# A change to a kernel

A Trainium2 kernel in raw Bass. Each change is traced through the code before it is run; then its result is given, and at the end why.

## The inputs

From the reference program:

~~~python
D_MODEL = 1024
BATCH = 1
SEQ = 512
DEPTH = 2
CTX_LEN = 256
GRID_W = 64
EPS = 1e-6
D_CONV = 512
CONV_WIDTH = 31
GLA_HEADS = 4
GLA_DK = 64
GLA_DV = 128
GLA_QK = GLA_HEADS * GLA_DK
GLA_V = GLA_HEADS * GLA_DV
GLA_RANK = 16
GLA_GATE_NORM = 16.0
GLA_CHUNK = 64
ATT_HEADS = 8
ATT_KV_HEADS = 2
ATT_GROUP = ATT_HEADS // ATT_KV_HEADS
ATT_HD = 64
ATT_Q = ATT_HEADS * ATT_HD
ATT_KV = ATT_KV_HEADS * ATT_HD
ATT_BLOCK = 128
ROPE_AXIS_DIM = ATT_HD // 2
ROPE_THETA = 10000.0
IN_SPLITS = (D_CONV, D_CONV, D_CONV,
             GLA_QK, GLA_QK, GLA_V, GLA_V, GLA_RANK, GLA_RANK,
             ATT_Q, ATT_KV, ATT_KV, ATT_Q,
             D_MODEL, D_MODEL, D_MODEL)
N_IN = sum(IN_SPLITS)
D_INNER = 2 * D_MODEL
D_MLSTM = D_INNER // 2
D_RET = D_INNER - D_MLSTM
N_HEADS_MLSTM = 4
N_HEADS_RET = 4
HD_M = D_MLSTM // N_HEADS_MLSTM
HD_R = D_RET // N_HEADS_RET
CONV_K = 4
CHUNK = 64
ROPE_BASE = 10000.0
D_IN_PROJ = 5 * D_MLSTM + 2 * N_HEADS_MLSTM + 4 * D_RET
def setup_inputs(seed=0):
    out = dict(first_inputs(seed))
    for name, value in second_inputs(seed + 1).items():
        if name != "x":
            out[name + "_2"] = value
    return out
def setup_inputs(seed=0):
    import zlib
    import numpy as np
    out = dict(_drawn_inputs(seed))
    spreads = {}
    factors = {'c_ctx': 2.73,
     'norm_g': 8.0,
     'b_mod': 6.256,
     'b_in': 8.0,
     'conv_dw_b': 8.0,
     'conv_ln_g': 8.0,
     'conv_ln_b': 8.0,
     'gla_b_gate': 7.698,
     'gla_norm_g': 8.0,
     'q_norm_g': 8.0,
     'k_norm_g': 8.0,
     'norm_g_2': 6.852,
     'conv_b_2': 190.577,
     'b_igate_2': 64.0,
     'gn_m_2': 60.093,
     'gn_r_2': 38.239,
     'final_g_2': 22.253}
    for name, (base, spread) in spreads.items():
        noise = np.random.default_rng([zlib.crc32(name.encode()), seed]).standard_normal(out[name].shape)
        drawn = base * np.exp(spread * noise) if base else spread * noise
        out[name] = jnp.asarray(drawn.astype(out[name].dtype))
    for name, factor in factors.items():
        out[name] = (out[name] * factor).astype(out[name].dtype)
    return out
~~~

## The kernel

This version passes the check below. Parts that the changes do not touch are left out, as marked.

~~~python
from contextlib import ExitStack
from itertools import chain
import numpy as np
import concourse.bass as bass
from concourse import mybir
F32 = mybir.dt.float32
I32 = mybir.dt.int32
ALU = mybir.AluOpType
ACT = mybir.ActivationFunctionType
AX = mybir.AxisListType
P = 128
D = 1024
KD = D // P
TC, TX = 256, 512
T = TC + TX
DEPTH = 2
EPS = 1e-6
HALF_PI = float(np.pi / 2)
C_VAL, C_GLU, C_CGATE, C_GQ, C_GK, C_GV, C_GG, C_LR, C_AQ, C_AK, C_AV, C_AG, C_M = (
    0, 512, 1024, 1536, 1792, 2048, 2560, 3072, 3104, 3616, 3744, 3872, 4384)
TAPS, PAD = 31, 15
GLA_CHUNK = 64
RANK = 16
C_MI, C_RQ = 5120, 5128
HEADS2, HD2, TAPS2 = 4, 256, 4
CH = 128
# ... lines 27 to 33 stand in the diff
    i = np.arange(P)
    c[:, K_ID:K_ID + P] = np.eye(P)
    c[:, K_HALF:K_HALF + P] = (i[:, None] // 64 == i[None] // 64) / 64.0
# ... lines 37 to 61 left out
    rope = np.stack([np.cos(ang), np.sin(ang)], 1).astype(np.float32)
    return c, m, rope
def mod_groups(l, a):
    todo = ([(0, g) for g in range(8, 12)] if l == 0 else []) + [(l + 1, g) for g in range(12)]
    n = len(todo) // 4
# ... lines 67 to 81 stand in the diff
            yield [("values", n, c)]
        yield [("turn", n, NCH - 1)]
# ... lines 84 to 95 left out
class Counts:
    def __init__(self, nc, ctx, known):
        self.nc, self.ctx, self.known, self.at, self.sems = nc, ctx, known, {}, {}
    def sem(self, name):
        if name not in self.sems:
            self.sems[name] = self.ctx.enter_context(self.nc.semaphore(name))
        return self.sems[name]
    def mark(self, key, name, count):
        assert key not in self.at, key
        self.at[key] = (name, count)
    def reached(self, key):
        if self.known is None:
            return self.sem("draft"), 1
        name, count = self.known[key]
        return self.sem(name), count
class Lane:
    def __init__(self, counts, eng, who):
        self.m, self.eng, self.who, self.name, self.n = counts, eng, who, None, {}
    def stage(self, name):
        self.name = f"{self.who}_{name}"
        self.n.setdefault(self.name, 0)
    def tell(self, key=None):
        self.n[self.name] += 1
        if key is not None:
            self.m.mark(key, self.name, self.n[self.name])
        return self.m.sem(self.name), 1
    def link(self, ins, key=None):
        ins.then_inc(*self.tell(key))
        self.eng.wait_ge(self.m.sem(self.name), self.n[self.name])
def write_program(nc, I, out, known):
    with ExitStack() as ctx:
        def sb(name, shape, dt=F32):
            return ctx.enter_context(nc.sbuf_tensor(name, shape, dt))
        m = Counts(nc, ctx, known)
        at = m.reached
        const = sb("const", [P, K_END])
        xT = sb("xT", [P, KD, T])
        hT = sb("hT", [P, KD, T])
        RING, SLOT = 4, 2048
        wring = sb("wring", [P, RING, SLOT])
        NSET = 7
        FIRST_SETS, LATER_SETS = [6, 0], [1, 2, 3, 4, 5]
        cols = sb("cols", [P, NSET, P])
        cT = sb("cT", [P, 24])
        modT = sb("modT", [P, 2, 24, 2])
        posi = sb("posi", [P, TX], I32)
        gsT = sb("gsT", [P, KD, 2])
        rstd = sb("rstd", [P, T])
        rope = sb("rope", [P, 2, TX])
# ... lines 145 to 147 left out
        arena = sb("arena", [P, A0 + A1 + A2])
        def cut(at, *shape):
            n = int(np.prod(shape))
            v = arena[:, at:at + n]
            if len(shape) == 2:
                v = v.rearrange("p (a b) -> p a b", b=shape[1])
            elif len(shape) == 3:
                v = v.rearrange("p (a b c) -> p a b c", b=shape[1], c=shape[2])
            return v, at + n
        res, _ = cut(0, 12, T)
# ... lines 158 to 174 left out
        gscan = sb("gscan", [P, T])
# ... lines 176 to 184 left out
        UO = {"c": 0, "x": TC + 2 * PAD}
        cg, _ = cut(A0 + A1, 4, T)
# ... lines 187 to 190 left out
        md, o = cut(A0 + 20 * T, 2, 512)
        assert o <= A0 + A1 + A2, o
        md_first, _ = cut(A0 + 15 * T, 2, 512)
        xin, _ = cut(A0, 6, D)
# ... lines 195 to 206 stand in the diff
        NM, o = cut(o, 260)
        HN, o = cut(o, 256)
        KW, o = cut(o, 256)
        C2, o = cut(o, 2, 260)
        UBs, o = cut(o, TX)
        rI, o = cut(o, TX)
        rF, o = cut(o, TX)
        rM, o = cut(o, TX)
# ... lines 215 to 228 stand in the diff
        ones = const[:, K_ONE:K_ONE + P]
        block = ctx.enter_context(nc.Block())
# ... lines 231 to 236 stand in the diff
        def set1(l):
            return [(I["norm_g"][l], 0, 8), (I["b_mod"][l], 8, 24),
# ... lines 239 to 253 left out
        def col(s, r):
            return cols[:, s, r:r + 1]
        @block.tensor
        def _(eng):
# ... lines 258 to 260 left out
            def claim(*banks):
                for b in banks:
                    if b in last_on:
                        eng.wait_ge(*at(("free", last_on.pop(b))))
            def next_bank(ring, key):
                turn_of[ring] += 1
                b = rings[0][ring][turn_of[ring] % len(rings[0][ring])]
                if b in last_on:
                    eng.wait_ge(*at(("free", last_on[b])))
# ... lines 270 to 272 left out
            def job(ring, key, mms):
                mms(bank[next_bank(ring, key)]).then_inc(*pe.tell(("full", key)))
            def weights(view, K, C, parts=None):
                n = len(plan)
                slot = wring[:, n % RING, 0:K * C].rearrange("p (k c) -> p k c", c=C)
# ... lines 278 to 281 left out
            def used(key):
                plan[-1][1] = key
            def wv(t, c0, C):
                return t[:, c0:c0 + C].rearrange("(k p) c -> p k c", p=P)
            def acc(parts):
                def mms(out):
                    for i, (o_, a, b_) in enumerate(parts):
                        last = eng.matmul(o_(out), a, b_, start=(i == 0), stop=(i == len(parts) - 1))
                    return last
                return mms
            def project(key, w, c, src, K, sg, ring="A", M=P):
                t0, n = SEG[sg]
                job(ring, key, acc([(lambda o_: o_[0:M, 0:n], w[:, k, c:c + M], src[:, k, t0:t0 + n])
                                    for k in range(K)]))
# ... lines 296 to 333 left out
            eng.wait_ge(*at("first rows in"))
# ... lines 335 to 357 left out
            def mod_finish(L, g):
                ncol = 2 if L < 2 else 1
                eng.wait_ge(*at(("mod summed", L, g)))
                i = mod_no[0] % 2
                mod_no[0] += 1
# ... lines 363 to 369 stand in the diff
            mod_no = [0]
            def square_sum(L, k):
                for i, sg in enumerate(["x", "c"] if L < 2 else ["x"]):
                    t0, n = SEG[sg]
                    eng.wait_ge(*at(("squares", L, sg, k)))
                    mm = eng.matmul(bank[4 + i][:, 0:n], ones, hT[:, k, t0:t0 + n], start=(k == 0), stop=(k == KD - 1))
                    mm.then_inc(*pe.tell(("ss", L, sg, k)))
            def gla_core(l, p, d, between, rate):
# ... lines 378 to 392 left out
                if d == 0 and (l, p) != (0, 0):
                    eng.wait_ge(*at(("gla out read", l if p else l - 1, 1 - p)))
# ... lines 395 to 403 left out
                for ui, u in enumerate(order):
# ... lines 405 to 408 left out
                    if outs:
                        eng.wait_ge(*at(("att masked", key, u)))
                        eng.wait_ge(*at(("gla v", l)))
                        for hh in range(2):
                            h = 2 * p + hh
                            c1 = col0 + (hh * 256 if sg == "c" else 0)
                            first = d == 0 and ((sg == "x" and u == 2) or (sg == "c" and u == 0 and hh == 0))
                            last = eng.matmul(accs[sg][hh][:, c1:c1 + P], gv[:, u, h * P:(h + 1) * P],
                                              AM[:, ui % 2, hh * P:(hh + 1) * P], start=first, stop=False,
                                              skip_group_check=True)
# ... lines 419 to 689 left out
            for l in range(DEPTH):
# ... lines 691 to 699 left out
                def gate_cols():
# ... lines 701 to 706 left out
                    eng.wait_ge(*at(("gate rows", l)))
                    job("A", ("gcols", l), mms)
                    def mms2(o_):
                        for h in range(4):
                            last = eng.matmul(o_[:, h * NCH:(h + 1) * NCH], const[0:4, K_SEL + h * P:K_SEL + (h + 1) * P],
                                              rI[0:4, P - 1:TX:P], start=True, stop=True)
                        return last
# ... lines 714 to 719 stand in the diff
                    q, v = qk2[b], vv[b]
                    if kind == "mod load":
                        if l < DEPTH - 1:
# ... lines 723 to 726 left out
                    elif kind == "out":
# ... lines 728 to 733 left out
                        eng.wait_ge(*at(("ys", l, 6)))
                        for k in range(14):
                            eng.matmul(bank[7 - j][:, 0:TX], w_out[j][:, k, :], ys[:, k, :], start=(k == 0), stop=False)
                    elif kind == "gates":
# ... lines 738 to 754 stand in the diff
                                                                     rU[0:4, :], start=True, stop=True))
                    else:
                        c = x[0]
                        k = (l, n, c)
                        ts = slice(c * P, (c + 1) * P)
                        W = HD2 if r else HD2 + 1
                        if kind == "scores":
                            eng.wait_ge(*at(("qk ready", l, n)))
                            job("V", ("s2", k), acc([(lambda o_: o_[:, 0:P], q[:, 2 + j, ts], q[:, j, ts]) for j in range(2)]))
                            if c < NCH - 1:
                                def mms(o_):
                                    for j in range(2):
                                        last = eng.transpose(o_[:, j * P:(j + 1) * P], q[:, 2 + j, ts], ident)
                                    return last
                                eng.wait_ge(*at(("qk ready", l, n)))
# ... lines 770 to 776 stand in the diff
                                job("V", ("inter", k), acc([(lambda o_: o_[:, 0:W], q[:, j, ts], C2[:, j, 0:W])
                                                            for j in range(2)]))
# ... lines 779 to 785 stand in the diff
                            def mms3(o_):
                                for j in range(2):
# ... lines 788 to 792 left out
                for j in range(OUT_EARLY):
                    key = ("y", L, j, "x")
                    eng.wait_ge(*at(("ys", l, 7)))
                    for k in range(14, 16):
                        mm = eng.matmul(bank[7 - j][:, 0:TX], w_out[j][:, k, :], ys[:, k, :], start=False, stop=(k == 15))
                    mm.then_inc(*pe.tell(("full", key)))
# ... lines 799 to 814 left out
            for u in range(4):
                for half in range(2):
# ... lines 817 to 821 left out
                    eng.wait_ge(*at(("h ready", 4, "x", KD - 1)))
                    job("A", ("final", u, half), mms)
        @block.scalar
        def _(eng):
            act = Lane(m, eng, "act")
            act.stage("start")
            def fn(out_, in_, func, key=None, **kw):
# ... lines 829 to 835 stand in the diff
                    evac(("xT", k, g), xT[:, k, t0:t0 + n], 0, n)
            evac(("cols", 6), cols[:, 6, :], 0, P)
            fn(cT[:, :], cols[:, 6, 8:32], ACT.Silu, ("cT",))
# ... lines 839 to 860 left out
            def tiles(name, l, dst, ntile, seg, func=ACT.Identity, b0=None, off=None, first=0):
                for j in range(first, first + ntile):
                    for sg in seg:
                        t0, n = SEG[sg]
                        t1 = off[sg] + PAD if off else t0
                        kw = {"bias": col(l, b0 + j)} if b0 is not None else {}
# ... lines 867 to 948 left out
            for l in range(DEPTH):
# ... lines 950 to 1059 left out
                for a in range(4):
                    mods = mod_groups(l, a)
# ... lines 1062 to 1078 left out
                            modulate(mods[2 + b_][0], [mods[2 + b_][1]])
                            act.stage("merge")
            act.stage("rotary")
# ... lines 1082 to 1088 stand in the diff
                head_of_layer(L)
                act.stage("cell_gates")
# ... lines 1091 to 1097 left out
                def silu(n, j):
                    eng.wait_ge(*at(("conv2", l, n, j)))
                    q = qk2[n % 2]
                    last = j == 3
                    cb = col(s, 96 + (8 if j >= 2 else 0) + 2 * (n % 4) + j % 2)
                    fn(q[:, j, :], q[:, j, :], ACT.Silu, ("qk ready", l, n) if last else None, bias=cb)
                for kind, n, *x in steps2():
# ... lines 1105 to 1109 left out
                    elif kind == "gates":
                        evac(("gcols", l), qcol[:, :, :, :], 0, 64)
                        fn(qcol[:, :, 0, :], qcol[:, :, 0, :], ACT.Exp)
# ... lines 1113 to 1144 stand in the diff
                    elif kind == "scores":
                        c = x[0]
                        k = (l, n, c)
                        if c < NCH - 1:
# ... lines 1149 to 1151 left out
                            elif n:
                                eng.wait_ge(*at(("full", ("dC", (l, n - 1, NCH - 2), 1))))
                            if not r:
                                eng.wait_ge(*at(("gate cols scaled", l)))
                            evac(("kT", k), KW, 0, HD2, ACT.Copy, scale=scale)
                            m.mark(("kw", k), *m.at[("free", ("kT", k))])
                    elif kind == "values":
                        c = x[0]
                        k = (l, n, c)
                        if c or n:
                            eng.wait_ge(*at(("hn", (l, n, c - 1) if c else (l, n - 1, NCH - 1))))
# ... lines 1163 to 1172 left out
        def _(eng):
            dve = Lane(m, eng, "dve")
            dve.stage("start")
            tt = lambda o_, a, b, op, key=None: dve.link(eng.tensor_tensor(o_, a, b, op), key)
            ts = lambda o_, a, s1, s2, op0, op1, key=None: dve.link(
# ... lines 1178 to 1182 left out
            M_, A_, S_ = ALU.mult, ALU.add, ALU.subtract
# ... lines 1184 to 1190 left out
            def modulate(L, g):
                i = len(mods_done) % 2
                slot, count = mod_slot[L, g]
                w = wring[:, slot, :].rearrange("p (k c) -> p k c", c=256)
                eng.wait_ge(m.sem(f"w_slot{slot}"), count)
                if len(mods_done) > 1:
# ... lines 1197 to 1203 stand in the diff
                            ("mod summed", L, g) if (c, k) == (ncol - 1, KD - 1) else None)
                mods_done.append((L, g))
            def norm(L):
# ... lines 1207 to 1209 left out
                if L < 4:
                    eng.wait_ge(*at(("free", (("mod", L), 7, 1))))
# ... lines 1212 to 1224 left out
            def gate_first(l, p, d):
# ... lines 1226 to 1229 left out
                eng.wait_ge(*at("gscan in"))
# ... lines 1231 to 1332 left out
            for l in range(DEPTH):
# ... lines 1334 to 1418 left out
                for a in range(4):
# ... lines 1420 to 1424 left out
                    for b_ in range(3):
                        eng.wait_ge(*at(("free", ("mout", l, a, b_, 1, last))))
# ... lines 1427 to 1430 left out
                eng.wait_ge(*at(("free", (("mod", l), 11, 1))))
# ... lines 1432 to 1443 left out
            PI = float(np.nextafter(np.float32(np.pi), np.float32(0)))
            cp(WT, posi[:, :])
            ts(WT, WT, const[:, K_FREQ:K_FREQ + 1], None, M_, None)
            ts(UBs, WT, float(1 / (2 * np.pi)), 12582912.0, M_, A_)
            ts(UBs, UBs, -12582912.0, None, A_, None)
# ... lines 1449 to 1458 stand in the diff
                dve.link(eng.memset(vv[b][:, :, HD2:HD2 + 1], 1.0))
            dve.link(eng.memset(small[0:4, 32:33], 0.0))
            dve.link(eng.memset(pre[:, :, 0:TAPS2 - 1], 0.0), ("pre zero", 0))
            for l in range(DEPTH):
# ... lines 1463 to 1468 stand in the diff
                eng.wait_ge(*at(("f ln", l)))
                eng.wait_ge(*at(("free", ("if", l))))
# ... lines 1471 to 1479 left out
                if l:
                    eng.wait_ge(*at(("pre read", l - 1, 7, 3)))
                    dve.link(eng.memset(pre[:, :, 0:TAPS2 - 1], 0.0), ("pre zero", l))
                def finish(n, c):
# ... lines 1484 to 1487 left out
                    src = NI
                    if c:
# ... lines 1490 to 1493 left out
                        src = NM
# ... lines 1495 to 1505 left out
                    if n or c:
                        eng.wait_ge(*at(("full", ("hT", (l, n, c - 1) if c else (l, n - 1, NCH - 1)))))
                    if not r:
# ... lines 1509 to 1512 left out
                        src = HN
                    dve.link(eng.bn_stats(small[:, 64:70], src[:, 0:HD2]))
                    dve.link(eng.bn_aggr(small[:, 54:56], small[:, 64:70]), ("var", k))
                    eng.wait_ge(*at(("sd", k)))
                    rcp(small[:, 57:58], small[:, 56:57])
                    ts(HN, src[:, 0:HD2], small[:, 54:55], small[:, 57:58], S_, M_, ("hn", k))
                for kind, n, *x in steps2():
                    h, r = n % 4, n // 4
                    if kind == "mod load":
                        if l < DEPTH - 1:
# ... lines 1523 to 1528 stand in the diff
                    elif kind == "ub":
                        kk = ("ub", l, n)
# ... lines 1531 to 1535 left out
                    elif kind == "scores":
# ... lines 1537 to 1539 left out
                        if n or c:
                            eng.wait_ge(*at(("full", ("intra", (l, n, c - 1) if c else (l, n - 1, NCH - 1)))))
# ... lines 1542 to 1549 left out
                    elif kind == "turn":
# ... lines 1551 to 1554 left out
                        eng.wait_ge(*at(("gates ready", l, n)))
                        for j in range(2):
                            y_ = ys[:, 2 * n + j, c * P:(c + 1) * P]
# ... lines 1558 to 1569 left out
        def _(eng):
            pool = Lane(m, eng, "pool")
            pool.stage("conv")
            def add_product(dst, src, w, scratch):
                pool.link(eng.tensor_scalar(scratch, src, w, 0.0, ALU.mult, ALU.add))
                pool.link(eng.tensor_tensor(dst, dst, scratch, ALU.add))
            for l in range(DEPTH):
# ... lines 1577 to 1580 left out
                for j in range(4):
                    for sg in segs(l):
# ... lines 1583 to 1586 left out
                        for t in range(TAPS):
                            src = up[:, j, UO[sg] + t:UO[sg] + t + n]
# ... lines 1589 to 1594 left out
                m.mark(("conv", l), pool.name, pool.n[pool.name])
            for l in range(DEPTH):
# ... lines 1597 to 1646 stand in the diff
                m.mark(key, name, 16 * n)
            eng.dma_start(const[:, :], I["const"]).then_inc(m.sem("const_in"), 16)
            sig("const_in", 1, "const in")
            eng.dma_start(xin[:, 2:6, :], I["x"][0].rearrange("(u p) d -> p u d", p=P)).then_inc(m.sem("x_in"), 16)
            eng.dma_start(xin[:, 0:2, :], I["ctx"][0].rearrange("(u p) d -> p u d", p=P)).then_inc(m.sem("x_in"), 16)
# ... lines 1652 to 1654 left out
            def load_rows(sets, sem):
                n_ = 0
                for s in sets:
                    if s in (2, 3):
                        eng.dma_start(rows[0:4 * TAPS, s, :], I["conv_dw_w"][s - 2].rearrange("t (j p) -> (t j) p", p=P))\
                           .then_inc(m.sem(sem), 16)
# ... lines 1661 to 1663 left out
                    for v, r0, n in whole:
                        eng.dma_start(rows[r0:r0 + n, s, :], v.rearrange("(r p) -> r p", p=P)).then_inc(m.sem(sem), 16)
                        n_ += 1
                    for v, r0 in halves:
                        for hf in range(2):
                            eng.dma_start(rows[r0:r0 + 1, s, hf * 64:hf * 64 + 64], v.unsqueeze(0)).then_inc(m.sem(sem), 16)
                            n_ += 1
                    if s < 2:
                        for d in range(2):
                            eng.dma_start(rows[B_LR:B_LR + 1, s, 32 * d:32 * d + RANK],
                                          I["b_in"][s, C_LR + RANK * d:C_LR + RANK * (d + 1)].unsqueeze(0)).then_inc(m.sem(sem), 16)
# ... lines 1675 to 1693 left out
            eng.dma_start(gscan[:, :], I["gscan"]).then_inc(m.sem("gscan_in"), 16)
            sig("gscan_in", 1, "gscan in")
            eng.dma_start(rope[:, :, :], I["rope"]).then_inc(m.sem("rope_in"), 16)
# ... lines 1697 to 1730 left out
    const, gscan, rope = shape_constants()
# ... lines 1732 to 1740 left out
    nc, _ = program(program(None)[1])
    r = _run(nc, [arrays], core_ids=[0])
    return r.results[0]["out_0"]
~~~

## The check

Each version is built for the chip and then run in the instruction-level simulator with its race detector on. The run must end, and the outputs must be finite and agree with the reference within bounds. A version can fail by a data race, a semaphore race, a deadlock, NaN or inf, wrong values, a read of memory that it has not written, or a refusal by the build. The simulator fills memory that was never written with NaN and refuses most reads of bytes that still belong to an earlier tile. The race detector takes semaphore waits and drains, with what follows from them, as order. Queue order serves between TensorE's matmuls and transposes, except in the row-tile case below; on another engine it does not order a compute instruction's write after an earlier compute instruction's read, whatever the distance. It also counts as data races, when nothing orders them, two engines on one PSUM bank and 32-partition quadrant, reads included; two matmuls from different row tiles of one tiling mode into one bank and quadrant; and two Pool instructions in which different Q7 cores both read or both write the same 16 partitions, the cores being counted from each operand's start partition. A wait on an engine's compute instruction covers its earlier compute instructions. Most reads of SBUF or PSUM bytes last written under another tensor's name are refused, padding included.

## Change 1, to the kernel above

~~~diff
--- before.py
+++ after.py
@@ -27,7 +27,9 @@
 NCH = TX // CH
 HEAD_TILES = [("k", 0), ("k", 1), ("q", 0), ("q", 1), ("q", 2), ("q", 3)]
 OUT_EARLY = 3
-K_ID, K_HALF, K_ONE, K_PERM, K_CAUS, K_ANTI, K_NEG, K_DEC, K_XI, K_ZETA, K_GCH, K_FREQ, K_SEL, K_END = np.cumsum(
+GROUPS2 = [5, 4]
+SEQ2 = [(l, n, i) for l in range(DEPTH) for n in range(2 * HEADS2) for i in range(GROUPS2[n // HEADS2])]
+K_ID, K_ONE, K_HALF, K_PERM, K_CAUS, K_ANTI, K_NEG, K_DEC, K_XI, K_ZETA, K_GCH, K_FREQ, K_SEL, K_END = np.cumsum(
     [0, 128, 128, 128, 128, 128, 128, 128, 512, 4, 4, 4, 1, 512]).tolist()
 def shape_constants():
     c = np.zeros((P, K_END), np.float32)
@@ -67,15 +69,16 @@
     return todo[a * n:(a + 1) * n]
 def steps2():
     def proj(n):
-        yield [("load", n, 0), ("qk", n, 0)]
-        yield [("qk", n, 1)] + [("mod", n, 2 * n - 3)] * (2 <= n < 8)
-        yield [("load", n, 1), ("qk", n, 2)]
-        yield [("qk", n, 3)]
-        yield [("load", n, 2), ("v", n, 0), ("v", n, 1)]
-        yield [("v", n, 2), ("v", n, 3)] + [("mod load", n, 2 * n - 2)] * (1 <= n < 7)
-        for b in range(1 if n // 4 else 2):
-            yield [("load", n, 3 + b), ("gate", n, b, 0)]
-            yield [("gate", n, b, 1)] + [("mod", n, 2 * n - 2), ("mod load", n, 2 * n - 1)] * (b == 0 and 1 <= n < 7)
+        for i in range(GROUPS2[n // 4]):
+            yield [("load", n, i), ("products", n, i)]
+            mods = []
+            if i == 0 and 2 <= n < 8:
+                mods = [("mod", n, 2 * n - 3)]
+            elif i == 2 and 1 <= n < 7:
+                mods = [("mod load", n, 2 * n - 2)]
+            elif i == 3 and 1 <= n < 7:
+                mods = [("mod", n, 2 * n - 2), ("mod load", n, 2 * n - 1)]
+            yield [("corners", n, i)] + mods
     def core(n):
         for c in range(NCH):
             yield ([("ub", n)] if c == 0 and n < 4 else []) + [("scores", n, c)] + ([("turn", n, c - 1)] if c else [])
@@ -195,12 +198,13 @@
         rows, _ = cut(0, NSET, P)
         xout, _ = cut(0, 4, D)
         ys, o = cut(0, 16, TX)
+        ys_flat = arena[:, 0:16 * TX]
         pre, o = cut(o, 4, TX + TAPS2 - 1 + 1)
         qk2, vv = [None] * 2, [None] * 2
         for b in range(2):
             qk2[b], o = cut(o, 4, TX)
             vv[b], o = cut(o, NCH, 260)
-        zt, o = cut(o, TX)
+        zt, o = cut(o, 2, TX)
         WT, o = cut(o, TX)
         SW, o = cut(o, P)
         NI, o = cut(o, 260)
@@ -215,14 +219,26 @@
         rB, o = cut(o, TX)
         rU, o = cut(o, TX)
         rW, o = cut(o, TX)
+        md2, o = cut(o, 2, 256)
+        tw = [[None] * 3, [None] * 3]
+        for b, i in ((0, 0), (0, 1), (1, 0), (1, 1)):
+            tw[b][i], o = cut(o, 4, P)
+        tw[0][2] = cols[:, 0:4, :]
+        tw[1][2] = const[:, K_HALF:K_HALF + 4 * P].rearrange("p (a b) -> p a b", b=P)
         assert o <= A0 + A1 + A2, (o, A0 + A1 + A2)
+        U2, W2 = posi[:, 0:256].bitcast(F32), posi[:, 256:512].bitcast(F32)
+        HALF = TX // 2
+        hsum = [hT[:, 0:4, 0:HALF], hT[:, 4:8, 0:HALF], xT[:, 0:4, 0:HALF], xT[:, 4:8, 0:HALF]]
+        quarter = [[hT[:, 4 * kh:4 * kh + 4, TC + th * HALF:TC + (th + 1) * HALF] for kh in range(2)] for th in range(2)]
+        pre_flat = pre.rearrange("p a b -> p (a b)")
+        zt_flat = zt.rearrange("p a b -> p (a b)")
         qcol = sb("qcol", [P, NCH, 4, 4])
         decc = sb("decc", [P, 4, NCH])
         ps = ctx.enter_context(nc.psum_tensor("ps", [P, 8, 512], F32))
         bank = [ps[:, i, :] for i in range(8)]
         NARROW, WIDE = {"A": [0, 1], "V": [2, 3]}, {"A": [0, 1, 4, 5], "V": [2, 3, 6, 7]}
         GLA_RINGS = {"A": [0, 1, 7], "V": [2, 3]}
-        CELL = {"A": [0, 1, 4, 6, 7], "V": [2, 3, 5]}
+        CELL, CELL_PRODUCTS = {"A": [6, 7], "V": [2, 3, 5]}, [0, 1, 4]
         LAST_HEAD = {"A": [0, 1, 4], "V": [2, 3]}
         turn_of, last_on, bank_of = {"A": 0, "V": 0}, {}, {}
         ident = const[:, K_ID:K_ID + P]
@@ -231,6 +247,7 @@
         landed = [0] * RING
         starts, plan = [], []
         mod_slot = {}
+        pair_slot = {}
         SEG = {"x": (TC, TX), "c": (0, TC)}
         def segs(l):
             return ["x", "c"] if l < DEPTH - 1 else ["x"]
@@ -363,7 +380,7 @@
                 for j in range(2):
                     def mms(o_):
                         for c in range(ncol):
-                            last = eng.matmul(o_[:, c:c + 1], (md_first if (L, g) < (0, 8) else md)[:, i, c * 256 + j * P:c * 256 + (j + 1) * P], ones[:, 0:1],
+                            last = eng.matmul(o_[:, c:c + 1], (md2 if L > 2 else md_first if (L, g) < (0, 8) else md)[:, i, c * 256 + j * P:c * 256 + (j + 1) * P], ones[:, 0:1],
                                               start=True, stop=True)
                         return last
                     job("A", (("mod", L), g, j), mms)
@@ -714,6 +731,38 @@
                     job("A", ("decay", l), mms2)
                 w2 = None
                 w_out, out_plan = [], []
+                def product(region, a, b_, first, turned):
+                    for u in range(2 if turned else 1):
+                        for k in range(4):
+                            o_, lhs, rhs = (region[:, u * P:(u + 1) * P], a[:, k, u * P:(u + 1) * P], b_[:, k, :]) if turned else (
+                                region, b_[:, k, :], a[:, k, :])
+                            mm = eng.matmul(o_, lhs, rhs, start=first and u == 0 and k == 0, stop=k == 3, skip_group_check=True)
+                    return mm
+                def products(k, w):
+                    t1, t2, _ = tw[SEQ2.index(k) % 2]
+                    x_, y_ = (CELL_PRODUCTS[(2 * SEQ2.index(k) + z) % 3] for z in range(2))
+                    turned = k[2] == 2
+                    claim(x_)
+                    product(bank[x_][:, 0:HALF], quarter[0][0], w[:, 0:4, 0:P], True, turned)
+                    eng.wait_ge(*at(("pair sums", k)))
+                    eng.wait_ge(*at(("h sums", l)))
+                    product(bank[x_][:, HALF:TX], hsum[1], t2, False, turned).then_inc(*pe.tell(("p16", k)))
+                    claim(y_)
+                    product(bank[y_][:, 0:HALF], hsum[2], w[:, 0:4, P:2 * P], True, turned).then_inc(*pe.tell(("p7", k)))
+                    product(bank[y_][:, HALF:TX], hsum[0], t1, False, turned).then_inc(*pe.tell(("p5", k)))
+                    bank_of["left", k], bank_of["right", k] = bank[x_], bank[y_]
+                    last_on[x_], last_on[y_] = ("left", k), ("right", k)
+                def corners(k, w):
+                    t4 = tw[SEQ2.index(k) % 2][2]
+                    turned = k[2] == 2
+                    eng.wait_ge(*at(("u2", k)))
+                    product(bank_of["left", k][:, 0:HALF], quarter[0][1], w[:, 4:8, 0:P], False, turned)\
+                        .then_inc(*pe.tell(("full", ("left", k))))
+                    eng.wait_ge(*at(("w2", k)))
+                    product(bank_of["right", k][:, 0:HALF], quarter[1][1], t4, False, turned)
+                    eng.wait_ge(*at(("c22", k)))
+                    product(bank_of["right", k][:, HALF:TX], hsum[3], w[:, 4:8, P:2 * P], False, turned)\
+                        .then_inc(*pe.tell(("full", ("right", k))))
                 for kind, n, *x in steps2():
                     h, r, b = n % 4, n // 4, n % 2
                     base = C_RQ if r else 0
@@ -738,17 +787,14 @@
                         gate_cols()
                     elif kind == "load":
                         w2 = weights(wv(wi, base + x[0] * D + h * HD2, HD2), KD, HD2)
-                    elif kind == "qk":
-                        project(("qk", l, n, x[0]), w2, (x[0] % 2) * P, hT, KD, "x")
-                        used(("full", ("qk", l, n, x[0])))
-                    elif kind == "v":
-                        u = x[0]
-                        job("A", ("v2", l, n, u), acc([(lambda o_: o_[:, 0:HD2], hT[:, k, TC + u * P:TC + (u + 1) * P],
-                                                        w2[:, k, :]) for k in range(KD)]))
-                        used(("full", ("v2", l, n, u)))
-                    elif kind == "gate":
-                        project(("gate2", l, n, x[0], x[1]), w2, x[1] * P, hT, KD, "x")
-                        used(("full", ("gate2", l, n, x[0], x[1])))
+                        slot = (len(plan) - 1) % RING
+                        pair_slot[l, n, x[0]] = slot, landed[slot]
+                        group_plan = len(plan) - 1
+                    elif kind == "products":
+                        products((l, n, x[0]), w2)
+                    elif kind == "corners":
+                        corners((l, n, x[0]), w2)
+                        plan[group_plan][1] = ("full", ("right", (l, n, x[0])))
                     elif kind == "ub":
                         eng.wait_ge(*at(("gate rows", l)))
                         job("V", ("ub", l, n), lambda o_: eng.matmul(o_[:, 0:TX], const[0:4, K_SEL + h * P:K_SEL + (h + 1) * P],
@@ -770,7 +816,8 @@
                                 job("A", ("kT", k), mms)
                         elif kind == "values":
                             eng.wait_ge(*at(("sw", k)))
-                            eng.wait_ge(*at(("v2 ready", l, n)))
+                            eng.wait_ge(*at(("free", ("left", (l, n, 2)))))
+                            eng.wait_ge(*at(("free", ("right", (l, n, 2)))))
                             job("A", ("intra", k), lambda o_: eng.matmul(o_[:, 0:W], SW[:, :], v[:, c, 0:W], start=True, stop=True))
                             if c > 0:
                                 eng.wait_ge(*at(("C", (l, n, c - 1), 1)))
@@ -779,7 +826,6 @@
                             if c < NCH - 1:
                                 for j in range(2):
                                     eng.wait_ge(*at(("kw", k)))
-                                    eng.wait_ge(*at(("v2 ready", l, n)))
                                     job("V", ("dC", k, j), lambda o_: eng.matmul(o_[:, 0:W], KW[:, j * P:(j + 1) * P], v[:, c, 0:W],
                                                                                  start=True, stop=True))
                         elif kind == "turn":
@@ -829,7 +875,10 @@
                 act.link(eng.activation(out_, in_, func, **kw), key)
             def evac(key, out_, lo, n, func=ACT.Copy, rows_=slice(0, P), **kw):
                 eng.wait_ge(*at(("full", key)))
-                fn(out_, bank_of[key][rows_, lo:lo + n], func, ("free", key), **kw)
+                src = bank_of[key][rows_, lo:lo + n]
+                if len(out_.shape) == 3:
+                    src = src.rearrange("p (a b) -> p a b", b=out_.shape[2])
+                fn(out_, src, func, ("free", key), **kw)
             for k in range(KD):
                 for g in ("x", "c"):
                     t0, n = SEG[g]
@@ -1082,7 +1131,7 @@
             eng.wait_ge(*at(("angles", 0)))
             fn(rope[:, 1, :], WT, ACT.Sin)
             eng.wait_ge(*at(("angles", 1)))
-            fn(rope[:, 0, :], zt, ACT.Sin, ("rotary",))
+            fn(rope[:, 0, :], zt[:, 0, :], ACT.Sin, ("rotary",))
             for l in range(DEPTH):
                 L = 2 + l
                 s = L + 2
@@ -1113,32 +1162,30 @@
                         fn(qcol[:, :, 1, :], qcol[:, :, 1, :], ACT.Exp, scale=-1.0)
                         fn(qcol[:, :, 2, :], qcol[:, :, 2, :], ACT.Exp, ("gate cols", l))
                         evac(("decay", l), decc[:, :, :], 0, 16, ACT.Exp)
-                    elif kind == "qk":
-                        j = x[0]
-                        if n or l:
-                            eng.wait_ge(*at(("pre read", l, n - 1, j) if n else ("pre read", l - 1, 7, j)))
-                        if r:
-                            evac(("qk", l, n, j), pre[:, j, 0:TX], 0, TX)
+                    elif kind == "corners":
+                        i = x[0]
+                        key = ("left", (l, n, i))
+                        if i < 2:
+                            if n or l:
+                                eng.wait_ge(*at(("pre read", l, n - 1, 2 * i) if n else ("pre read", l - 1, 7, 2 * i)))
+                            p0 = 0 if r else TAPS2 - 1
+                            evac(key, pre[:, 2 * i, p0:p0 + HALF], 0, HALF)
+                        elif i == 2:
+                            evac(key, vv[b][:, 0:2, 0:P], 0, HALF)
+                        elif i == 3:
+                            f = ACT.Silu if r else ACT.Sigmoid
+                            evac(key, ys[:, 2 * n, 0:HALF], 0, HALF, f)
+                            eng.wait_ge(*at(("free", ("right", (l, n, i)))))
+                            fn(ys_flat[:, 2 * n * TX + HALF:2 * (n + 1) * TX], ys_flat[:, 2 * n * TX + HALF:2 * (n + 1) * TX], f,
+                               ("gates ready" if r else "gate o", l, n))
                         else:
-                            evac(("qk", l, n, j), pre[:, j, TAPS2 - 1:TAPS2 - 1 + TX], 0, TX)
-                            if j:
-                                silu(n, j - 1)
-                    elif kind == "v":
-                        u = x[0]
-                        if not r and u == 0:
-                            silu(n, 3)
-                        evac(("v2", l, n, u), vv[b][:, u, 0:HD2], 0, HD2)
-                        if u == NCH - 1:
-                            m.mark(("v2 ready", l, n), *m.at[("free", ("v2", l, n, u))])
-                    elif kind == "gate":
-                        b_, j = x
-                        key = ("gate2", l, n, b_, j)
-                        if b_ == 1:
-                            if n or j:
-                                eng.wait_ge(*at(("zt free", l, n, j)))
-                            evac(key, zt, 0, TX, ACT.Silu)
-                        else:
-                            evac(key, ys[:, 2 * n + j, :], 0, TX, ACT.Silu if r else ACT.Sigmoid)
+                            if n:
+                                eng.wait_ge(*at(("gates ready", l, n - 1)))
+                            evac(key, zt_flat[:, 0:HALF], 0, HALF, ACT.Silu)
+                            eng.wait_ge(*at(("free", ("right", (l, n, i)))))
+                            fn(zt_flat[:, HALF:], zt_flat[:, HALF:], ACT.Silu, ("gate z", l, n))
+                        if not r and i:
+                            silu(n, i - 1)
                     elif kind == "ub":
                         eng.wait_ge(*at(("wt logs", l, n)))
                         fn(WT, WT, ACT.Exp, ("wt", l, n))
@@ -1197,7 +1244,7 @@
                     eng.wait_ge(*at(("full", (("mod", mods_done[-2][0]), mods_done[-2][1], 1))))
                 ncol, col0 = (2, 0) if L < 2 else (1, 16)
                 for c in range(ncol):
-                    sums = (md_first if (L, g) < (0, 8) else md)[:, i, c * 256:(c + 1) * 256]
+                    sums = (md2 if L > 2 else md_first if (L, g) < (0, 8) else md)[:, i, c * 256:(c + 1) * 256]
                     ts(sums, w[:, 0, :], cT[:, col0 + 8 * c:col0 + 8 * c + 1], None, M_, None)
                     for k in range(1, KD):
                         stt(sums, w[:, k, :], cT[:, col0 + 8 * c + k:col0 + 8 * c + k + 1], sums, M_, A_,
@@ -1449,10 +1496,11 @@
             for c_ in (C1, C2_, C3):
                 stt(WT, UBs, -c_, WT, M_, A_)
             ts(WT, WT, PI, -PI, ALU.min, ALU.max, ("angles", 0))
-            ts(zt, WT, HALF_PI, None, A_, None)
-            ts(UBs, zt, PI, -2 * float(np.pi), ALU.is_gt, M_)
-            tt(zt, zt, UBs, A_)
-            ts(zt, zt, PI, -PI, ALU.min, ALU.max, ("angles", 1))
+            zr = zt[:, 0, :]
+            ts(zr, WT, HALF_PI, None, A_, None)
+            ts(UBs, zr, PI, -2 * float(np.pi), ALU.is_gt, M_)
+            tt(zr, zr, UBs, A_)
+            ts(zr, zr, PI, -PI, ALU.min, ALU.max, ("angles", 1))
             dve.link(eng.memset(gscan[0:4, 0:TX], 1.0))
             dve.link(eng.memset(gscan[0:4, 0:TX:CH], 0.0))
             for b in range(2):
@@ -1463,6 +1511,13 @@
                 L = 2 + l
                 s = L + 2
                 norm(L)
+                dve.stage("h_sums")
+                for k in range(KD):
+                    eng.wait_ge(*at(("h ready", L, "x", k)))
+                tt(hsum[0], quarter[1][0], quarter[1][1], A_)
+                tt(hsum[1], hsum[0], quarter[0][0], S_)
+                tt(hsum[2], quarter[0][0], quarter[1][0], S_)
+                tt(hsum[3], quarter[0][1], hsum[1], S_, ("h sums", l))
                 dve.stage("cell_gates")
                 R = slice(0, 4)
                 v3 = lambda x_: x_[R, :].rearrange("p (a b) -> p a b", b=CH)
@@ -1523,6 +1578,51 @@
                             dve.stage("modulation")
                             modulate(L + 1, x[0])
                             dve.stage("cell")
+                    elif kind == "products":
+                        i = x[0]
+                        k = (l, n, i)
+                        left, right = bank_of["left", k], bank_of["right", k]
+                        eng.wait_ge(*at(("p16", k)))
+                        tt(U2, left[:, 0:HALF], left[:, HALF:TX], A_, ("u2", k))
+                        eng.wait_ge(*at(("p7", k)))
+                        tt(W2, right[:, 0:HALF], U2, A_, ("w2", k))
+                        if i < 2 and (n or l):
+                            for j in (2 * i, 2 * i + 1):
+                                eng.wait_ge(*at(("pre read", l, n - 1, j) if n else ("pre read", l - 1, 7, j)))
+                        if i < 2:
+                            p0 = HALF if r else HALF + TAPS2 - 1
+                            c22 = pre[:, 2 * i + 1, p0:p0 + HALF]
+                        elif i == 2:
+                            c22 = vv[b][:, 2:4, P:2 * P]
+                        else:
+                            if i == 4 and n:
+                                eng.wait_ge(*at(("gates ready", l, n - 1)))
+                            c22 = ys[:, 2 * n + 1, HALF:TX] if i == 3 else zt[:, 1, HALF:TX]
+                        d_, w_ = right[:, HALF:TX], W2
+                        if i == 2:
+                            d_, w_ = (z.rearrange("p (a b) -> p a b", b=P) for z in (d_, w_))
+                        eng.wait_ge(*at(("p5", k)))
+                        tt(c22, d_, w_, A_, ("c22", k))
+                    elif kind == "corners":
+                        i = x[0]
+                        k = (l, n, i)
+                        right = bank_of["right", k]
+                        eng.wait_ge(*at(("full", ("right", k))))
+                        if i == 2:
+                            u_ = U2.rearrange("p (a b) -> p a b", b=P)
+                            tt(vv[b][:, 2:4, 0:P], right[:, 0:HALF].rearrange("p (a b) -> p a b", b=P), u_, A_)
+                            tt(vv[b][:, 0:2, P:2 * P], right[:, HALF:TX].rearrange("p (a b) -> p a b", b=P), u_, A_, ("free", ("right", k)))
+                        else:
+                            if i < 2:
+                                a0 = 2 * i * (TX + TAPS2) + HALF + (0 if r else TAPS2 - 1)
+                                both = pre_flat[:, a0:a0 + 2 * (HALF + TAPS2)].rearrange("p (a b) -> p a b", b=HALF + TAPS2)[:, :, 0:HALF]
+                            elif i == 3:
+                                a0 = 2 * n * TX + HALF
+                                both = ys_flat[:, a0:a0 + TX].rearrange("p (a b) -> p a b", b=HALF)
+                            else:
+                                both = zt_flat[:, HALF:HALF + TX].rearrange("p (a b) -> p a b", b=HALF)
+                            tt(both, right.rearrange("p (a b) -> p a b", b=HALF), U2.unsqueeze(1).broadcast_to([P, 2, HALF]), A_,
+                               ("free", ("right", k)))
                     elif kind == "gates":
                         eng.wait_ge(*at(("gate cols", l)))
                         ts(qcol[:, :, 2, :], qcol[:, :, 2, :], 1.0 / 16, None, M_, None, ("gate cols scaled", l))
@@ -1597,50 +1697,66 @@
                 L = 2 + l
                 s = L + 2
                 pool.stage("cell")
+                def pair_sums(k):
+                    at_ = SEQ2.index(k)
+                    slot, count = pair_slot[k]
+                    w = wring[:, slot, :].rearrange("p (k c) -> p k c", c=2 * P)
+                    t1, t2, t4 = tw[at_ % 2]
+                    eng.wait_ge(m.sem(f"w_slot{slot}"), count)
+                    if at_ >= 2:
+                        eng.wait_ge(*at(("full", ("right", SEQ2[at_ - 2]))))
+                    pool.link(eng.tensor_tensor(t1, w[:, 0:4, P:2 * P], w[:, 0:4, 0:P], ALU.subtract))
+                    pool.link(eng.tensor_tensor(t2, w[:, 4:8, P:2 * P], t1, ALU.subtract))
+                    pool.link(eng.tensor_tensor(w[:, 0:4, P:2 * P], w[:, 4:8, P:2 * P], w[:, 0:4, P:2 * P], ALU.subtract))
+                    pool.link(eng.tensor_tensor(t4, w[:, 4:8, 0:P], t2, ALU.subtract), ("pair sums", k))
+                def taps(n, j):
+                    h, q = n % 4, qk2[n % 2]
+                    eng.wait_ge(*at(("free", ("left", (l, n, j // 2)))))
+                    eng.wait_ge(*at(("free", ("right", (l, n, j // 2)))))
+                    if n >= 2:
+                        eng.wait_ge(*at(("full", ("hT", (l, n - 2, NCH - 1)))))
+                    eng.wait_ge(*at(("pre zero", l)))
+                    for t in range(TAPS2):
+                        src = pre[:, j, t:t + TX]
+                        w = col(s, 32 + 16 * t + (8 if j >= 2 else 0) + 2 * h + j % 2)
+                        if t == 0:
+                            pool.link(eng.tensor_scalar(q[:, j, :], src, w, None, ALU.mult))
+                        else:
+                            add_product(q[:, j, :], src, w, UBs)
+                    m.mark(("conv2", l, n, j), pool.name, pool.n[pool.name])
+                    m.mark(("pre read", l, n, j), pool.name, pool.n[pool.name])
+                def turned_pair(n, i):
+                    q = qk2[n % 2]
+                    eng.wait_ge(*at(("free", ("left", (l, n, i)))))
+                    eng.wait_ge(*at(("free", ("right", (l, n, i)))))
+                    eng.wait_ge(*at(("full", ("hT", (l, n - 2, NCH - 1)))))
+                    eng.wait_ge(*at(("rotary",)))
+                    a, b_ = pre[:, 2 * i, 0:TX], pre[:, 2 * i + 1, 0:TX]
+                    for out_, x1, x2, op in ((q[:, 2 * i, :], a, b_, ALU.subtract), (q[:, 2 * i + 1, :], b_, a, ALU.add)):
+                        pool.link(eng.tensor_tensor(out_, x1, rope[:, 0, :], ALU.mult))
+                        pool.link(eng.tensor_tensor(UBs, x2, rope[:, 1, :], ALU.mult))
+                        pool.link(eng.tensor_tensor(out_, out_, UBs, op))
+                    for j in (2 * i, 2 * i + 1):
+                        m.mark(("pre read", l, n, j), pool.name, pool.n[pool.name])
+                    if i:
+                        m.mark(("qk ready", l, n), pool.name, pool.n[pool.name])
+                pair_sums((l, 0, 0))
                 for kind, n, *x in steps2():
-                    h, r, b = n % 4, n // 4, n % 2
-                    q = qk2[b]
-                    if kind == "qk":
-                        j = x[0]
-                        eng.wait_ge(*at(("free", ("qk", l, n, j))))
-                        if n >= 2:
-                            eng.wait_ge(*at(("full", ("hT", (l, n - 2, NCH - 1)))))
-                        if not r:
-                            eng.wait_ge(*at(("pre zero", l)))
-                            for t in range(TAPS2):
-                                src = pre[:, j, t:t + TX]
-                                w = col(s, 32 + 16 * t + (8 if j >= 2 else 0) + 2 * h + j % 2)
-                                if t == 0:
-                                    pool.link(eng.tensor_scalar(q[:, j, :], src, w, None, ALU.mult))
-                                else:
-                                    add_product(q[:, j, :], src, w, UBs)
-                            m.mark(("conv2", l, n, j), pool.name, pool.n[pool.name])
-                            m.mark(("pre read", l, n, j), pool.name, pool.n[pool.name])
-                        elif j % 2:
-                            eng.wait_ge(*at(("rotary",)))
-                            a, b_ = pre[:, j - 1, 0:TX], pre[:, j, 0:TX]
-                            for out_, x1, x2, op in ((q[:, j - 1, :], a, b_, ALU.subtract), (q[:, j, :], b_, a, ALU.add)):
-                                pool.link(eng.tensor_tensor(out_, x1, rope[:, 0, :], ALU.mult))
-                                pool.link(eng.tensor_tensor(UBs, x2, rope[:, 1, :], ALU.mult))
-                                pool.link(eng.tensor_tensor(out_, out_, UBs, op))
-                            for jj in (j - 1, j):
-                                m.mark(("pre read", l, n, jj), pool.name, pool.n[pool.name])
-                            if j == 3:
-                                m.mark(("qk ready", l, n), pool.name, pool.n[pool.name])
-                    elif kind == "gate" and not r:
-                        b_, j = x
-                        if b_ == 1:
-                            eng.wait_ge(*at(("free", ("gate2", l, n, 1, j))))
-                            pool.link(eng.tensor_tensor(ys[:, 2 * n + j, :], ys[:, 2 * n + j, :], zt, ALU.mult))
-                            if j == 0:
-                                m.mark(("zt free", l, n, 1), pool.name, pool.n[pool.name])
-                            else:
-                                m.mark(("gates ready", l, n), pool.name, pool.n[pool.name])
-                                if n < 3:
-                                    m.mark(("zt free", l, n + 1, 0), pool.name, pool.n[pool.name])
-                    elif kind == "gate" and x[1] == 1:
-                        eng.wait_ge(*at(("free", ("gate2", l, n, 0, 1))))
-                        m.mark(("gates ready", l, n), *m.at[("free", ("gate2", l, n, 0, 1))])
+                    h, r = n % 4, n // 4
+                    if kind == "products":
+                        i = x[0]
+                        if i == 0 and 0 < n <= 4:
+                            eng.wait_ge(*at(("gate o", l, n - 1)))
+                            eng.wait_ge(*at(("gate z", l, n - 1)))
+                            y_ = ys[:, 2 * n - 2:2 * n, :]
+                            pool.link(eng.tensor_tensor(y_, y_, zt, ALU.mult), ("gates ready", l, n - 1))
+                        later = SEQ2[SEQ2.index((l, n, i)) + 1:][:1]
+                        if later and later[0][0] == l:
+                            pair_sums(later[0])
+                        if i and not r:
+                            taps(n, i - 1)
+                        elif 0 < i < 3:
+                            turned_pair(n, i - 1)
         @block.sync
         def _(eng):
             def sig(name, n, key):
~~~

### Trace

1. Hunks in order.
- Constants: `K_ONE` and `K_HALF` swap places; `GROUPS2`, `SEQ2` are added.
- `steps2`: qk/v/gate steps become `products` and `corners` per 256-column weight group.
- Buffers: `zt` doubles; `md2` and four `tw` tiles are added; `tw[0][2]` reuses `cols` sets 0 to 3, `tw[1][2]` reuses `const` from `K_HALF`; `U2`/`W2` lie in `posi`; `hsum` lies in the context part of `hT`/`xT`.
- Banks: `CELL["A"]` becomes [6, 7]; `CELL_PRODUCTS` takes [0, 1, 4].
- PE: `md2` for L > 2; `product`, `products`, `corners`; `pair_slot`; waits on `v2 ready` become waits on free `left`/`right`.
- ACT: `evac` reshapes; left corners are evacuated, gates get Silu/Sigmoid.
- DVE: `h sums`, `u2`, `w2`, `c22`, right corners.
- Pool: `pair_sums`, `taps`, `turned_pair`, gate product.

2. Is the seven-product algebra right? With A[th][kh] = `quarter` and B the weight quarters: hsum0 = A21+A22 (S1), hsum1 = S1-A11 (S2), hsum2 = A11-A21 (S3), hsum3 = A12-S2 (S4). Pool gives t1 = B12-B11, t2 = B22-t1, w[0:4,P:] = B22-B12, t4 = B21-t2. PE puts P1 and P6 = S2·t2 in left, P7 = S3·T3 and P5 = S1·t1 in right. U2 = P1+P6, W2 = U2+P7, c22 = W2+P5. Corners: left low gains A12·B21, giving C11. Right low gains A22·t4, and adding U2 gives C21. Right high gains S4·B22, and adding U2 gives C12. The algebra closes, and t3 is written in place only after t1 and t2 have read B12.

3. Accumulation bits. `start=first and u == 0 and k == 0` clears the bank once, for P1 or P7. The second half, first=False, meets clear bits and overwrites; corners meet set bits and add. That follows the PSUM page's rule of `first_mm` only on the first matmul in the bank. For turned group i = 2, u = 1 writes columns 128 to 255 with clear bits, also right.

4. Banks by hand: index 0 takes x=0, y=1; index 1 takes x=4, y=0; index 2 takes x=1, y=4. `claim(y_)` at index 1 waits for ("left", k0) to be freed, and ACT frees it after its full signal. No bank is reused while open. The corners of index 0 are issued before the products of index 1, so the wait has its producer earlier.

5. Are left-bank accesses ordered engine against engine? PE tells `p16` on the last matmul of P6, the last write to left before corners. DVE waits `p16`, reads left, and tells `u2`; PE waits `u2` before writing left low. ACT reads after `("full", ("left", k))`. Ordered throughout.

6. The right bank, k = (0, 0, 0), bank 1. PE: `product(bank[y_][:, 0:HALF], hsum[2], ...).then_inc(*pe.tell(("p7", k)))`, then at once `product(bank[y_][:, HALF:TX], hsum[0], t1, ...).then_inc(*pe.tell(("p5", k)))`. No wait stands between them. DVE: `eng.wait_ge(*at(("p7", k)))`, then `tt(W2, right[:, 0:HALF], U2, A_, ("w2", k))`; its wait on `p5` comes only after that. Could another wait cover P5? `p16` is earlier than `p7` on PE, and each `tell` has its own count, so `p7` says nothing of P5. The read of bank 1 columns 0:256 is therefore unordered with four matmuls writing bank 1 columns 256:512, in all four quadrants. Disjoint columns do not help: the Trainium skill's PSUM page says that a TensorE write and a VectorE access to one bank and quadrant collide whatever the address. This is an unordered pair on every schedule, at the first group.

7. The same bank in corners. PE waits `w2` and writes `bank_of["right", k][:, 0:HALF]` with t4; the `c22` wait stands only before the hsum3 product. DVE, after telling `w2`, runs `tt(c22, d_, w_, A_, ("c22", k))`, reading right[HALF:TX]. PE's t4 matmuls and that read are unordered too: a second conflict of the same kind.

8. Operand legality: `tt(U2, left[:, 0:HALF], left[:, HALF:TX], A_, ...)` has two PSUM tensor inputs. The PSUM page says that VectorE may take at most one and that the chip reads the second as zeros with no error. On silicon U2 would lose P6. Whether the builder refuses this or the simulator models it is not shown by printed lines; the page's "report no error" speaks against a refusal, without deciding it.

9. Space: ys 8192, pre 2064, qk2/vv 6176, zt 1024, and the printed rest through tw lead to about 25792 columns if no buffer is hidden; A0, A1 and A2 are left out, so the total cannot be compared. The assertion guards it.

10. Aliases. `tw[1][2]` covers K_HALF, K_PERM, K_CAUS, K_ANTI (columns 256 to 767); `ones` at 128 and K_NEG at 768 are spared. Whether an unprinted cell line reads K_CAUS is left out. `cols` sets 0 to 3 serve the first part; the cell uses s = 4 and 5. The first `pair_sums` waits only on its w_slot; what the load waits on is left out, so no finding. `hsum` in the context columns is written after `h ready` at L = 2, where only "x" is normed.

11. Pool weights. `pair_sums` reuses tw[b] after `("full", ("right", SEQ2[at_ - 2]))`, told after the last reader of t4, with t1 and t2 read earlier on PE. The slot is released by the same right-full key through `plan[group_plan][1]`. The first cross-step trip, at_ = 1, is issued after the products of index 0 and needs no release. No cycle appears.

12. Weighing. The algebra, bits and bank rotation hold. The right bank is read by DVE after `p7` while PE writes P5, certain to be unordered from the first group, and step 7 repeats it. The rival is a refusal of the two-PSUM-input add at build, which would come sooner but rests on an unseen check. The forecast is a data race by PSUM bank conflict.

Verdict before the run: it fails with a data race (chance of passing: 4 in 100).

### Result

The version was refused by the build.

~~~text
AssertionError: tensor_tensor: in0 and in1 cannot both be in PSUM; an instruction reads at most one non-scalar input from PSUM (copy one to SBUF first)
  line 1856, in program: return nc, write_program(nc, args, out, known)
  line 1219, in write_program: @block.vector
  line 1586, in _: tt(U2, left[:, 0:HALF], left[:, HALF:TX], A_, ("u2", k))
  line 1223, in <lambda>: tt = lambda o_, a, b, op, key=None: dve.link(eng.tensor_tensor(o_, a, b, op), key)
~~~

## Trying a fix

Step 8 found it: line 1586 is the `U2` add with in0 `left[:, 0:HALF]` and in1 `left[:, HALF:TX]`, line 1223 its lambda. P1 can pass through SBUF. Steps 6 and 7's races need `p5` before `W2` and `c22` before t4; `pair_sums` likely needs an arena guard.

~~~diff
--- before.py
+++ after.py
@@ -759,7 +759,6 @@
                     product(bank_of["left", k][:, 0:HALF], quarter[0][1], w[:, 4:8, 0:P], False, turned)\
                         .then_inc(*pe.tell(("full", ("left", k))))
-                    eng.wait_ge(*at(("w2", k)))
+                    eng.wait_ge(*at(("c22", k)))
                     product(bank_of["right", k][:, 0:HALF], quarter[1][1], t4, False, turned)
-                    eng.wait_ge(*at(("c22", k)))
                     product(bank_of["right", k][:, HALF:TX], hsum[3], w[:, 4:8, P:2 * P], False, turned)\
                         .then_inc(*pe.tell(("full", ("right", k))))
@@ -1584,6 +1583,7 @@
                         left, right = bank_of["left", k], bank_of["right", k]
                         eng.wait_ge(*at(("p16", k)))
-                        tt(U2, left[:, 0:HALF], left[:, HALF:TX], A_, ("u2", k))
-                        eng.wait_ge(*at(("p7", k)))
+                        cp(U2, left[:, 0:HALF])
+                        tt(U2, left[:, HALF:TX], U2, A_, ("u2", k))
+                        eng.wait_ge(*at(("p5", k)))
                         tt(W2, right[:, 0:HALF], U2, A_, ("w2", k))
                         if i < 2 and (n or l):
@@ -1602,5 +1602,4 @@
                         if i == 2:
                             d_, w_ = (z.rearrange("p (a b) -> p a b", b=P) for z in (d_, w_))
-                        eng.wait_ge(*at(("p5", k)))
                         tt(c22, d_, w_, A_, ("c22", k))
                     elif kind == "corners":
@@ -1741,4 +1740,5 @@
                     if i:
                         m.mark(("qk ready", l, n), pool.name, pool.n[pool.name])
+                eng.wait_ge(*at(("h sums", l)))
                 pair_sums((l, 0, 0))
                 for kind, n, *x in steps2():
~~~

Each add now has one PSUM input, and `U2` keeps its value and place. In the right bank both DVE reads follow P5 and precede the t4 writes. The `h sums` wait makes no cycle, since those sums need nothing from this layer's `pair_sums`. No space is added. What remains is a hidden fault: an alias of `const`, `cols` or the arena with a reader that is left out, or the unseen space total. A pass is somewhat likelier than not. Chance of passing: 66 in 100.

The patched version failed with a data race.

~~~text
RaceCondition: Single-core race (core 0)
WRITE(arena) without proper synchronization with prior op READ(arena) which is PE instruction #4460, but this WRITE is only synchronized with PE instructions through #4455.
Prior Instruction I-6635 :  PE Matmult wait:S[dve_cell]>=152 out=[dt.float32@ps_set+1536:[[4096, 128], [1, 257]]] in=[dt.float32@arena_set+15912:[[25856, 128], [1, 257]], dt.float32@arena_set+19000:[[25856, 128], [1, 128]]] start_tensor_calc=True stop_tensor_calc=True tile_size=(128, 128) tile_position=(0, 0)  update:S[pe_proj2]++1
Current Instruction I-18338 : DVE TensorTensor wait:S[dve_cell]>=155 out=[dt.float32@arena_set+16040:[[25856, 128], [260, 2], [1, 128]]] in=[dt.float32@ps_set+768:[[4096, 128], [1, 256]], dt.float32@posi_set+256:[[512, 128], [1, 256]]] op=AluOpType.add  update:S[dve_cell]++1
~~~

### A second try, on top of the first

The first fault is gone: the build passes, and a second fault shows. The written address 16040 is `vv[1]` (base 15392) plus 2*260+128, the `c22` output `vv[b][:, 2:4, P:2 * P]`. Its source ps+768 is bank 1, columns 256 on; a group-2 right product of an odd head never uses bank 1, but head 2 (index 12) does. PE #4460 reads `vv[1][:, 2]` with `KW` half 1 (19000): the `dC` product of chunk 2, so of odd head 1. Head 2 should write `vv[0]`. In the vector block the loop sets only `h, r`, so `b` stays 1 from the `memset` loop over `vv[b]`; the change's new `vv[b]` lines in `products` and `corners` use it. Setting `b` per head mends all three writes; tensor already sets it, and Pool takes `n % 2`.

~~~diff
--- before.py
+++ after.py
@@ -1572,5 +1572,5 @@
                     ts(HN, src[:, 0:HD2], small[:, 54:55], small[:, 57:58], S_, M_, ("hn", k))
                 for kind, n, *x in steps2():
-                    h, r = n % 4, n // 4
+                    h, r, b = n % 4, n // 4, n % 2
                     if kind == "mod load":
                         if l < DEPTH - 1:
~~~

With `b = n % 2` head 2 writes `vv[0]`, whose last readers belong to head 0 and precede `p16` of the group on PE, for which DVE has waited. Even heads also get their right-bank columns in the buffer that `values` reads. No wait or space is added, so no new deadlock arises. The remaining risk is a later fault: the `const` and `cols` aliases, a left-out reader, or the values themselves. Chance of passing: 73 in 100.

The patched version passed the check.

The pass confirms that both reported faults, the refusal by the build and the data race, are gone. The `p5`/`c22` reorder and the `h sums` wait were not tested alone; that wait guesses at left-out lines and may be more order than needed. The two patches together cure both faults. They also take away two overlaps, the `W2` add with P5 and the t4 product with the `c22` add, which were the bank conflicts of steps 6 and 7, and they add a DVE copy per group. The patched version was not run on a chip.

## Why change 1 failed

The deciding rule is the message's: at most one non-scalar input from PSUM per instruction. The Trainium skill's page on PSUM states the same limit for VectorE. The other new adds keep it: W2 takes `right` and U2, c22 takes `right` and W2, and the corners take `right` and U2. Before the change, PE accumulated each `qk`, `v` and `gate` projection whole in its bank, and ACT copied it out, so for these no add of two products existed.

The second fault falls under the rule that a write on one engine must be ordered, by waits and what follows from them, after another engine's earlier read of the same bytes. Here the two `vv` tiles give that separation, but only if each engine picks the tile by the head's parity. Before the change ACT wrote all of the values, and the printed DVE steps did not use `vv[b]`. The new writes moved into a loop whose `b` was left over from an earlier loop.

On a chip. The build refuses this version, so no program exists and nothing reaches a chip.

The trace in hindsight. Step 8 had the faulting line and rule, then went wrong in weighing them: it took "report no error", which the page says of the hardware, as evidence against a refusal by the builder. Step 12 therefore put a race first. A rule on an instruction's operands can be tested as the instruction is created, before any order between engines exists.

Steps 6 and 7 described two genuine unordered pairs on the right bank. No run met them: the build stopped first, and the first patch already ordered both. The patched version has DVE wait for `p5` before the W2 add, and PE wait for `c22` before the first right corner.

Step 2 has a small slip: only t1 reads B12, while t2 reads B22 and t1. The in-place write of t3 is still safe, since `pool.link` makes Pool wait for t1 before it.

No step visited `b` on DVE, and the first try missed it too. The fault stood in printed lines, not in a hidden alias, a left-out reader or the space total, as that try expected. Besides the race, the stale value would have put the three value quarters that DVE writes for every even head into `vv[1]`, while ACT wrote the fourth to `vv[0]`. The race detector stopped the run before any values were compared.

To carry over. When a change adds partial products held in PSUM, list the memory of both tensor inputs of every new VectorE instruction, and rank a breach of this operand rule ahead of any race, because the build refuses it before anything runs. For code moved into another engine's function, check that each variable it uses is set for the current step there, and does not merely keep a value from an earlier loop.
